# A change to a kernel

A Trainium2 kernel in raw Bass. Each change is traced through the code before it is run; then its result is given, and at the end why.

## The inputs

From the reference program:

~~~python
D_MODEL = 1024
BATCH = 1
SEQ = 512
DEPTH = 2
N_EVEN = (DEPTH + 1) // 2
N_ODD = DEPTH // 2
POOL_WINDOWS = (2, 4, 8, 16)
POOL_GROUPS = 4
POOL_WIDTH = D_MODEL // 2
POOL_GDIM = POOL_WIDTH // POOL_GROUPS
SGU_GROUPS = 4
SGU_WIDTH = D_MODEL // 2
SGU_GDIM = SGU_WIDTH // SGU_GROUPS
SGU_CHUNK = 128
EVEN_IN = POOL_WIDTH + 2 * SGU_WIDTH
EVEN_MIX = POOL_WIDTH + SGU_WIDTH
NSA_HEADS = 8
NSA_KV_GROUPS = 2
NSA_HPG = NSA_HEADS // NSA_KV_GROUPS
NSA_HEAD_DIM = 64
NSA_WIDTH = NSA_HEADS * NSA_HEAD_DIM
NSA_KV_WIDTH = NSA_KV_GROUPS * NSA_HEAD_DIM
CMP_BLOCK = 32
CMP_STRIDE = 16
CMP_HIDDEN = 128
SEL_BLOCK = 64
SEL_TOPK = 16
WINDOW = 512
Q_BLOCK = 128
FORCE_SCORE = 1.0e4
ROPE_THETA = 500000.0
ROPE_DIM = NSA_HEAD_DIM // 4
RET_HEADS = 4
RET_HEAD_DIM = 128
RET_WIDTH = RET_HEADS * RET_HEAD_DIM
RET_CHUNK = 128
RET_THETA = 10000.0
ODD_IN = NSA_WIDTH + 6 * NSA_KV_WIDTH + 3 * NSA_HEADS + 4 * RET_WIDTH
ODD_MIX = NSA_WIDTH + RET_WIDTH
NEG_INF = -1.0e30
SEG = 128
def setup_inputs(seed=0):
    out = dict(first_inputs(seed))
    for name, value in second_inputs(seed + 1).items():
        if name != "x":
            out[name + "_2"] = value
    return out
def setup_inputs(seed=0):
    import zlib
    import numpy as np
    out = dict(_drawn_inputs(seed))
    spreads = {}
    factors = {'ev_sgu_ln_b': 4.5,
     'od_cmp_k_pos': 8.0,
     'attn_norm_2': 3.878,
     'out_norm_dil_2': 5.611,
     'out_norm_fox_2': 5.974,
     'ffn_norm_2': 7.216,
     'b_router_group_2': 8.0,
     'b_router_expert_2': 8.0,
     'final_norm_2': 2.728}
    for name, (base, spread) in spreads.items():
        noise = np.random.default_rng([zlib.crc32(name.encode()), seed]).standard_normal(out[name].shape)
        drawn = base * np.exp(spread * noise) if base else spread * noise
        out[name] = __import__('jax').numpy.asarray(drawn.astype(out[name].dtype))
    for name, factor in factors.items():
        out[name] = (out[name] * factor).astype(out[name].dtype)
    return out
~~~

## The kernel

This version passes the check below. Parts that the changes do not touch are left out, as marked.

~~~python
import numpy as np
from contextlib import ExitStack
# ... lines 3 to 8 stand in the diff
ACT = mybir.ActivationFunctionType
AX = mybir.AxisListType
P = 128
D = 1024
T = 512
MT = T // P
KT = D // P
F = 2816
FT = F // P
EV = 1536
OD = 3352
W2 = 3080
DH = 64
NH = 8
RH, RD = 4, 128
NC, CB, CS = 31, 32, 16
# ... lines 25 to 29 left out
WR = 4096
# ... lines 31 to 34 left out
TW = 640
class Chain:
    def __init__(self, eng, sem, base=0):
        self.eng, self.sem, self.n = eng, sem, base
# ... lines 39 to 43 left out
def program(nc, a, out):
    h2_dram = nc.dram_tensor("h2_rows", [T, D], fp32).ap()
    slot_dram = nc.dram_tensor("expert_rows", [NB * P, D], fp32).ap()
    bias_dram = nc.dram_tensor("distance_bias", [NH, TW], fp32).ap()
    ctx = ExitStack()
    with ctx:
        def sb(name, shape, dt=fp32):
# ... lines 51 to 68 stand in the diff
        ident_b = sb("ident_b", [P, P], bf16)
# ... lines 70 to 74 left out
        PB = ctx.enter_context(nc.psum_tensor("PB", [P, 8, 512], fp32))
        s_const = sem("const_loaded")
        idle = sb("idle", [P, 2])
# ... lines 78 to 93 stand in the diff
                eng.wait_ge(s, v)
            for dst, src in chunks[n]["loads"]:
                eng.dma_start(dst, src).then_inc(ring_full[n % 3], 16)
        shared = {}
        class Sig:
            def __init__(self, name, total):
                if name not in shared:
                    shared[name] = [sem(name), 0]
                self.sem, self.base = shared[name]
                shared[name][1] += total
# ... lines 104 to 112 stand in the diff
                self.xn = Sig("norm_scaled", n)
                self.tr = Sig("norm_transposed", 2 * MT)
# ... lines 115 to 124 stand in the diff
                                             self.src[:, m, c0:c1], ACT.Square,
                                             accum_out=stat[:, 8 * i + m:8 * i + m + 1]).then_inc(self.sq.sem, 1)
                        n += 1
# ... lines 128 to 133 stand in the diff
                for m in range(MT):
                    if self.normed:
                        for i, (c0, c1) in enumerate(self.parts):
                            dve.wait_ge(*self.stats.at(m * np_ + i + 1))
# ... lines 138 to 150 left out
            def evac(self, dve, m):
# ... lines 152 to 164 stand in the diff
                        pe.wait_ge(*self.xn.at((m + 1) * len(self.parts)))
                    else:
                        pe.wait_ge(self.ready[0], self.ready[1](m))
# ... lines 168 to 174 stand in the diff
                        t.then_inc(self.tr.sem, 1)
            def ready_tile(self, m):
                return self.ht.at(2 * (m + 1))
        class Proj:
# ... lines 179 to 193 stand in the diff
                    e = fn(u)[0]
                    cnt[e] += 1
                    self.who.append((e, cnt[e]))
                self.total = cnt
                self.out = {e: Sig("proj_out_" + e, cnt[e]) for e in cnt}
# ... lines 199 to 225 stand in the diff
                        else:
                            nc.vector.tensor_copy(self.dst[:, m, c0:c1], PB[:, (4 + u) % 8, 0:c1 - c0]
                                                  ).then_inc(self.out["dve"].sem, 1)
            def wait_all(self, eng):
                for e in ("act", "dve"):
# ... lines 231 to 240 stand in the diff
                self.rec = Sig("down_rstd", n)
                self.dc = Sig("down_scaled", n)
# ... lines 243 to 267 stand in the diff
                for m in range(MT):
                    nc.scalar.activation(SIL[:, 0:2, :], PB[:, 2 * m:2 * m + 2, :], ACT.Square,
                                         accum_out=stat[:, m:m + 1]).then_inc(self.sq.sem, 1)
                    act.wait_ge(*self.sq.at(m + 1))
# ... lines 272 to 277 stand in the diff
                        nc.vector.tensor_tensor(X[:, m, :], PB[:, 2 * m:2 * m + 2, :].rearrange("p a b -> p (a b)"),
                                                X[:, m, :], ALU.add).then_inc(self.xr.sem, 1)
                    return
                wait_gain(dve, self.gain_row)
# ... lines 282 to 290 left out
            def ready(self):
                return self.xr.sem, lambda m: self.xr.base + m + 1
        class GateUp:
            def __init__(self, name, norm, wg, wu):
                self.norm = norm
                self.gm = Sig("ffn_gate_mm", FT)
                self.um = Sig("ffn_up_mm", FT)
                self.sl = Sig("ffn_silu", FT)
                self.hid = Sig("ffn_hidden", FT + 3)
# ... lines 300 to 355 stand in the diff
        def wait_gain(eng, r):
            eng.wait_ge(s_gain[r % 2], 16 * (r // 2 + 1))
        def load_gain(eng, r):
            src = gain_rows[r].rearrange("(a n) -> a n", a=1).to_broadcast([P, D])
            eng.dma_start(GP[:, r % 2, :], src).then_inc(s_gain[r % 2], 16)
# ... lines 361 to 366 left out
        def zpart(words, shape_str=None, **kw):
# ... lines 368 to 379 left out
        uT = zpart(2 * 512, "p (s t) -> p s t", s=2)
        pscale = zpart(4)
        bnst = zpart(4 * 6, "p (m s) -> p m s", m=4)
        bnag = zpart(4 * 2, "p (m s) -> p m s", m=4)
        s_ev = sem("even_consts")
# ... lines 385 to 393 left out
        e_us = sem("ev_uT")
# ... lines 395 to 402 stand in the diff
            t.then_inc(e_wt, 1)
# ... lines 404 to 438 left out
        def even_act(act):
            act.wait_ge(e_bn, 2 * MT)
            nc.scalar.activation(stat[:, 40:44], bnag[:, :, 1], ACT.Sqrt, bias=stat[:, 61:62], scale=1.0).then_inc(e_sd, 1)
            for g in range(4):
# ... lines 443 to 445 left out
# ... lines 446 to 462 stand in the diff
# ... lines 463 to 482 left out
# ... lines 483 to 496 stand in the diff
        p_od = Proj("od_in", n3, a["od_w_in"][0], OD, Zo, alt)
# ... lines 498 to 511 left out
        cmp_n = []
        c_h = sem("cmp_hidden_mm")
# ... lines 514 to 520 stand in the diff
# ... lines 521 to 532 left out
        decay = BIAS[:, 0:RH, :]
        gnr = BIAS[:, RH, :]
        R_q, R_k, R_v = [ST[:, i * 512:(i + 1) * 512].rearrange("p (m d) -> p m d", m=MT) for i in range(3)]
        RqT, RkT = HT[:, 0, :], HT[:, 1, :]
        Rs = [HT[:, 2 + j, 0:T - j * P] for j in range(MT)]
# ... lines 538 to 544 stand in the diff
# ... lines 545 to 553 left out
            c1 = 6.28125
# ... lines 555 to 619 left out
        def ret_act(act):
# ... lines 621 to 623 left out
            with act.Fori(0, RH) as h:
                for i, dst in enumerate((RqT, RkT)):
                    act.wait_ge(t_mm, h * 2 + i + 1)
                    nc.scalar.activation(dst, PB[:, i, :], ACT.Copy).then_inc(t_ev, 1)
                act.wait_ge(t_y, h + 1)
                nc.scalar.activation(SBI[:, 0, :].rearrange("p (m d) -> p m d", m=MT),
                                     Zo[:, :, bass.ds(h * RD + RG_, RD)], ACT.Silu).then_inc(t_g, 1)
# ... lines 631 to 637 stand in the diff
# ... lines 638 to 718 left out
            def __init__(self, name, pairs, units, staged, kinds):
                self.name, self.pairs, self.units, self.staged = name, pairs, units, staged
                self.NU = len(units)
                self.stg = sem(name + "_staged")
                self.tm = sem(name + "_T_mm")
                self.te = sem(name + "_T")
                self.qk = sem(name + "_scores_mm")
                self.mx = sem(name + "_max")
                self.bi = sem(name + "_biased")
                self.ex = sem(name + "_exp")
                self.tr = sem(name + "_PT_mm")
                self.pa = sem(name + "_PT_even")
                self.pd = sem(name + "_PT_odd")
                self.pv = sem(name + "_out_mm")
                self.sc = sem(name + "_scale")
                self.oe = sem(name + "_out")
                self.nb = sum(u["bias"] is not None for u in units)
# ... lines 736 to 871 left out
            def done(self, eng):
                eng.wait_ge(self.oe, 2 + self.pairs * self.NU)
# ... lines 874 to 912 left out
        def nsa_keys_act(act):
            for k, dst in enumerate(ksT + kwT):
# ... lines 915 to 924 stand in the diff
        lf = sb("lf", [P, MT, NH])
# ... lines 926 to 937 left out
        b_ld = sem("bias_table")
# ... lines 939 to 980 left out
        def bias_dve(dve):
            dve.wait_ge(b_mm, 1)
# ... lines 983 to 992 stand in the diff
        def st2(k, w):
            buf, kk = (ST, k) if k < 8 else (STG, k - 8)
# ... lines 995 to 1015 left out
# ... lines 1016 to 1021 stand in the diff
            pool.wait_ge(g_c, 2)
            pool.wait_ge(s_one, 4)
            p_2.wait_all(pool)
            with pool.Fori(0, 4) as it:
                pool.wait_ge(two.oe, it * two.NU + 2)
                for p in range(2):
# ... lines 1028 to 1030 left out
                    for k, src in enumerate((QA_, KA_, QF_, KF_, VA_, VF_)):
                        dst = st2(6 * p + k, DH + 2 if k in (2, 3) else DH)
                        nc.gpsimd.tensor_copy(dst[:, :, 0:DH], z(src)).then_inc(two.stg, 1)
                    nc.gpsimd.tensor_copy(st2(6 * p + 2, DH + 2)[:, :, DH:DH + 1], h(0)).then_inc(two.stg, 1)
# ... lines 1035 to 1042 stand in the diff
        brt = Zr(36)
# ... lines 1044 to 1047 left out
        L = lambda n: Zr(MT * n).rearrange("p (m n) -> p m n", m=MT)
        gm, g_oh, g_t, g1 = L(1), L(4), L(4), L(1)
# ... lines 1050 to 1214 left out
        Ob = [ST[:, 0:D], ST[:, D:2 * D], Z[:, moe0 + 3 * D:moe0 + 4 * D]]
# ... lines 1216 to 1223 stand in the diff
        m_wd = [sem(f"expert_down_w{s}") for s in range(3)]
# ... lines 1225 to 1410 left out
        def last_act(act):
            for m in range(MT):
# ... lines 1413 to 1416 left out
                nc.scalar.activation(stat[:, 16 + m:17 + m], stat[:, m:m + 1], ACT.Sqrt, bias=stat[:, 60:61],
                                     scale=1.0 / D).then_inc(l_st, 1)
# ... lines 1419 to 1436 left out
        def _(pool):
# ... lines 1438 to 1449 left out
            for dst, src in ((poolA, a["c_poolA"]), (poolB, a["c_poolB"]),
                             (poolW, a["ev_pool_w"][0].rearrange("g c d -> c g d")),
                             (sguW, a["ev_sgu_w"][0].rearrange("g t s -> t g s")),
# ... lines 1453 to 1466 stand in the diff
                             (causal_b[:], a["c_causal"]), (cmask_b[:], a["c_cmask"]), (ident_b[:], a["c_ident"])):
                pool.dma_start(dst, src, allow_slow_non_contiguous=True).then_inc(s_od, 16)
            for dst, src in ((bfr[:], a["b_forget_2"].to_broadcast([P, NH])), (rb[:], a["rel_bias_2"])):
# ... lines 1470 to 1475 stand in the diff
            load_gain(pool, 3)
            nsa.done(pool)
            for dst, src in ((ohot, a["c_onehot"]), (badd, a["c_badd"].to_broadcast([NH, TW]))):
                pool.dma_start(dst, src, allow_slow_non_contiguous=True).then_inc(s_2b, 16)
# ... lines 1480 to 1493 stand in the diff
# ... lines 1494 to 1506 left out
        def _(act):
# ... lines 1508 to 1517 left out
            p_od.take(act, "act")
# ... lines 1519 to 1525 stand in the diff
            d_f1.act(act)
            n5.act(act)
            p_2.take(act, "act")
# ... lines 1529 to 1534 stand in the diff
            last_act(act)
        @block.vector
        def _(dve):
# ... lines 1538 to 1549 left out
            p_od.take(dve, "dve")
# ... lines 1551 to 1567 stand in the diff
            n_y2.dve(dve)
# ... lines 1569 to 1575 left out
        def _(pe):
# ... lines 1577 to 1579 left out
# ... lines 1580 to 1590 stand in the diff
            cmp_pe(pe)
            nsa_keys_pe(pe)
# ... lines 1593 to 1608 stand in the diff
def shape_constants():
# ... lines 1610 to 1619 left out
    decay = np.zeros((P, RH, T), f)
# ... lines 1621 to 1661 left out
~~~

## The check

Each version is built for the chip and then run in the instruction-level simulator with its race detector on. The run must end, and the outputs must be finite and agree with the reference within bounds. A version can fail by a data race, a semaphore race, a deadlock, NaN or inf, wrong values, a read of memory that it has not written, or a refusal by the build. The simulator fills memory that was never written with NaN and refuses most reads of bytes that still belong to an earlier tile.

## Change 1, to the kernel above

~~~diff
--- before.py
+++ after.py
@@ -3,6 +3,7 @@
 import concourse.bass as bass
 from concourse import mybir
 fp32 = mybir.dt.float32
+fp32r = mybir.dt.float32r
 bf16 = mybir.dt.bfloat16
 i32 = mybir.dt.int32
 ALU = mybir.AluOpType
@@ -51,18 +52,26 @@
             return ctx.enter_context(nc.sbuf_tensor(name, shape, dt))
         def sem(name):
             return ctx.enter_context(nc.semaphore(name))
+        OPS_AT = -(-nc.sbuf_base // 32) * 32
+        RING_AT = OPS_AT + 4 * 2 * KT * T
+        sb("arena", [P, 2 * KT * T + 3 * WR])
+        OPS = nc.alloc_sbuf_tensor_at("OPS", [P, 2 * KT, T], fp32, offset=OPS_AT)
+        OPS_R = nc.alloc_sbuf_tensor_at("OPS_R", [P, 2 * KT, T], fp32r, offset=OPS_AT)
+        RING = nc.alloc_sbuf_tensor_at("RING", [P, 3 * WR], fp32, offset=RING_AT)
+        RING_R = nc.alloc_sbuf_tensor_at("RING_R", [P, 3 * WR], fp32r, offset=RING_AT)
+        HT = OPS[:, 0:KT]
+        HTH, HTL = OPS_R[:, 0:KT], OPS_R[:, KT:2 * KT]
+        BIAS = OPS[:, KT:KT + NH]
         X = sb("X", [P, MT, D])
-        HT = sb("HT", [P, KT, T])
         Y = sb("Y", [P, MT, D])
-        RING = sb("RING", [P, 3 * WR])
         Z = sb("Z", [P, MT * OD])
-        BIAS = sb("BIAS", [P, NH, 512])
         ST = sb("ST", [P, 2112])
         WK = sb("WK", [P, 3072])
         PR = WK[:, 0:1024].rearrange("p (s n) -> p s n", s=2)
         SBI = WK[:, 1024:2048].rearrange("p (s n) -> p s n", s=2)
         PTS = WK[:, 2048:3072].rearrange("p (s k n) -> p s k n", s=2, k=4)
         SIL = WK[:, 0:1536].rearrange("p (s n) -> p s n", s=3)
+        RAW = WK[:, 2048:3072].rearrange("p (s n) -> p s n", s=2)
         GP = sb("GP", [P, 2, D])
         ident = sb("ident", [P, P])
         ones = sb("ones", [P, P])
@@ -78,16 +87,44 @@
         s_gains = sem("gains_loaded")
         s_x = sem("x_loaded")
         ring_full = [sem(f"ring_full{i}") for i in range(3)]
+        s_whi = sem("weights_high")
+        s_wlo = sem("weights_low")
         chunks = []
+        HW = WR // 2
+        split_done = {"act": 0, "dve": 0}
         def ring_slot(n):
             return RING[:, (n % 3) * WR:(n % 3 + 1) * WR]
         def arrived(eng, n):
             eng.wait_ge(ring_full[n % 3], chunks[n]["value"])
-        def add_chunk(*loads):
+        def add_chunk(*loads, words=0):
             n = len(chunks)
-            before = chunks[n - 3]["value"] if n >= 3 else 0
-            chunks.append({"loads": loads, "value": before + 16 * len(loads), "done": None})
+            assert len(loads) == 2
+            splits = (chunks[-1]["splits"] if n else 0) + (1 if words else 0)
+            chunks.append({"loads": loads, "value": 32 * (n // 3 + 1), "done": None, "words": words, "splits": splits})
             return n
+        def split_chunk(eng, name, n, it=0):
+            c, o = chunks[n], (n % 3) * WR
+            raw, high = slice(o, o + c["words"]), slice(o + HW, o + HW + c["words"])
+            if name == "act":
+                eng.wait_ge(ring_full[n % 3], it * 32 + c["value"])
+                nc.scalar.activation(RING_R[:, high], RING[:, raw], ACT.Copy).then_inc(s_whi, 1)
+            else:
+                eng.wait_ge(s_whi, it * 3 + c["splits"])
+                nc.vector.tensor_tensor(RING_R[:, raw], RING[:, raw], RING_R[:, high].bitcast(fp32), ALU.subtract).then_inc(s_wlo, 1)
+        def split_to(eng, name, n):
+            for c in range(split_done[name], min(n, len(chunks))):
+                if chunks[c]["words"]:
+                    split_chunk(eng, name, c)
+            split_done[name] = max(n, split_done[name])
+        def wait_split(eng, n, it=0):
+            eng.wait_ge(s_wlo, it * 3 + chunks[n]["splits"])
+        def parts(n):
+            o, w = (n % 3) * WR, chunks[n]["words"]
+            return RING_R[:, o + HW:o + HW + w], RING_R[:, o:o + w]
+        def product(o, x, w, start, stop):
+            nc.tensor.matmul(o, x[0], w[0], start=start, stop=False)
+            nc.tensor.matmul(o, x[0], w[1], start=False, stop=False)
+            return nc.tensor.matmul(o, x[1], w[0], start=False, stop=stop)
         def load_chunk(eng, n):
             if n >= 3:
                 s, v = chunks[n - 3]["done"]
@@ -104,9 +141,11 @@
             def at(self, v):
                 return self.sem, v + self.base
         class Norm:
-            def __init__(self, name, src, ready, parts, gain=None, rows=None, normed=True):
+            def __init__(self, name, src, ready, parts, gain=None, rows=None, normed=True, split=True):
                 self.name, self.src, self.ready, self.parts = name, src, ready, parts
-                self.gain, self.rows, self.normed = gain, rows, normed
+                self.gain, self.rows, self.normed, self.split = gain, rows, normed, split
+                self.raw = Sig("norm_raw", 2 * MT if split else 0)
+                self.hi = Sig("norm_high", 2 * MT if split else 0)
                 n = MT * len(parts) if normed else 0
                 self.stats = Sig("norm_stats", n)
                 self.rec = Sig("norm_rstd", n)
@@ -115,10 +154,8 @@
                 self.ht = Sig("norm_ht", 2 * MT)
                 self.sq = Sig("norm_square", n)
             def act(self, act):
-                if not self.normed:
-                    return
-                n, c = 0, 0
-                for m in range(MT):
+                n = 0
+                for m in range(MT if self.normed else 0):
                     act.wait_ge(self.ready[0], self.ready[1](m))
                     for i, (c0, c1) in enumerate(self.parts):
                         nc.scalar.activation(SIL[:, 0:2, :].rearrange("p a b -> p (a b)")[:, 0:c1 - c0],
@@ -128,6 +165,13 @@
                         act.wait_ge(*self.sq.at(n))
                         nc.scalar.activation(stat[:, 16 + 8 * i + m:17 + 8 * i + m], stat[:, 8 * i + m:8 * i + m + 1],
                                              ACT.Sqrt, bias=stat[:, 60:61], scale=1.0 / (c1 - c0)).then_inc(self.stats.sem, 1)
+                for u in range(2 * MT if self.split else 0):
+                    act.wait_ge(*self.raw.at(u + 1))
+                    nc.scalar.activation(self.place(HTH, u), RAW[:, u % 2, :].rearrange("p (a b) -> p a b", a=4), ACT.Copy
+                                         ).then_inc(self.hi.sem, 1)
+            def place(self, t, u):
+                m, hf = u // 2, u % 2
+                return t[:, 4 * hf:4 * hf + 4, m * P:(m + 1) * P]
             def dve(self, dve):
                 np_ = len(self.parts)
                 nx = 0
@@ -152,13 +196,20 @@
                 for hf in range(2):
                     u = 2 * m + hf
                     dve.wait_ge(*self.tr.at(u + 1))
-                    dst = HT[:, 4 * hf:4 * hf + 4, m * P:(m + 1) * P]
+                    dst = RAW[:, hf, :].rearrange("p (a b) -> p a b", a=4) if self.split else self.place(HT, u)
+                    done = (self.raw if self.split else self.ht).sem
+                    if self.split and m:
+                        dve.wait_ge(*self.ht.at(u - 1))
                     src = PB[:, u % 4, :].rearrange("p (a b) -> p a b", a=4)
                     if self.gain is None:
-                        nc.vector.tensor_copy(dst, src).then_inc(self.ht.sem, 1)
+                        nc.vector.tensor_copy(dst, src).then_inc(done, 1)
                     else:
                         g = gains[:, self.gain, 4 * hf:4 * hf + 4].unsqueeze(2).to_broadcast([P, 4, P])
-                        nc.vector.tensor_tensor(dst, src, g, ALU.mult).then_inc(self.ht.sem, 1)
+                        nc.vector.tensor_tensor(dst, src, g, ALU.mult).then_inc(done, 1)
+                for u in range(2 * m, 2 * m + 2 if self.split else 0):
+                    dve.wait_ge(*self.hi.at(u + 1))
+                    nc.vector.tensor_tensor(self.place(HTL, u), RAW[:, u % 2, :].rearrange("p (a b) -> p a b", a=4),
+                                            self.place(HTH, u).bitcast(fp32), ALU.subtract).then_inc(self.ht.sem, 1)
             def pe(self, pe):
                 for m in range(MT):
                     if self.normed:
@@ -168,7 +219,7 @@
                     for hf in range(2):
                         u = 2 * m + hf
                         if u >= 4:
-                            pe.wait_ge(*self.ht.at(u - 3))
+                            pe.wait_ge(*(self.raw if self.split else self.ht).at(u - 3))
                         for k in range(4):
                             t = nc.tensor.transpose(PB[:, u % 4, k * P:(k + 1) * P],
                                                     Y[:, m, (4 * hf + k) * P:(4 * hf + k + 1) * P], ident[:])
@@ -179,15 +230,17 @@
             def __init__(self, name, norm, w, width, dst, fn):
                 self.name, self.norm, self.dst, self.fn = name, norm, dst, fn
                 self.cols = [(c, min(c + 512, width)) for c in range(0, width, 512)]
-                self.mm = Sig("proj_mm", MT * len(self.cols))
+                self.mm = Sig("proj_mm", (MT + 1) * len(self.cols))
                 w_v = w.rearrange("(k p) n -> p k n", p=P)
                 self.n0 = len(chunks)
                 for j, (c0, c1) in enumerate(self.cols):
                     wd = c1 - c0
-                    n = len(chunks)
-                    dst_ = ring_slot(n)[:, 0:KT * wd].rearrange("p (k n) -> p k n", k=KT)
-                    add_chunk((dst_, w_v[:, :, c0:c1]))
-                    chunks[n]["done"] = self.mm.at(MT * (j + 1))
+                    for hf in range(2):
+                        n = len(chunks)
+                        dst_ = ring_slot(n)[:, 0:4 * wd].rearrange("p (k n) -> p k n", k=4)
+                        add_chunk((dst_[:, 0:2], w_v[:, 4 * hf:4 * hf + 2, c0:c1]),
+                                  (dst_[:, 2:4], w_v[:, 4 * hf + 2:4 * hf + 4, c0:c1]), words=4 * wd)
+                        chunks[n]["done"] = self.mm.at((MT + 1) * j + (1 if hf == 0 else MT + 1))
                 self.who = []
                 cnt = {"act": 0, "dve": 0}
                 for u in range(MT * len(self.cols)):
@@ -199,27 +252,32 @@
             def pe(self, pe):
                 for j, (c0, c1) in enumerate(self.cols):
                     wd = c1 - c0
-                    w = ring_slot(self.n0 + j)[:, 0:KT * wd].rearrange("p (k n) -> p k n", k=KT)
-                    arrived(pe, self.n0 + j)
-                    for m in range(MT):
-                        u = MT * j + m
-                        if j == 0:
-                            pe.wait_ge(*self.norm.ready_tile(m))
-                        if u >= 8:
-                            e, v = self.who[u - 8]
-                            pe.wait_ge(*self.out[e].at(v))
-                        for k in range(KT):
-                            t = nc.tensor.matmul(PB[:, (4 + u) % 8, 0:wd], HT[:, k, m * P:(m + 1) * P], w[:, k, :],
-                                                 start=(k == 0), stop=(k == KT - 1))
-                        t.then_inc(self.mm.sem, 1)
+                    for hf in range(2):
+                        n = self.n0 + 2 * j + hf
+                        wait_split(pe, n)
+                        wh, wl = [x.rearrange("p (k n) -> p k n", k=4) for x in parts(n)]
+                        for m in range(MT):
+                            u = MT * j + m
+                            if j == 0:
+                                pe.wait_ge(*self.norm.ready_tile(m))
+                            if u >= 8 and hf == 0:
+                                e, v = self.who[u - 8]
+                                pe.wait_ge(*self.out[e].at(v))
+                            for k in range(4):
+                                c = slice(m * P, (m + 1) * P)
+                                t = product(PB[:, (4 + u) % 8, 0:wd], (HTH[:, 4 * hf + k, c], HTL[:, 4 * hf + k, c]),
+                                            (wh[:, k], wl[:, k]), start=(hf + k == 0), stop=(hf == 1 and k == 3))
+                            if hf == 1 or m == MT - 1:
+                                t.then_inc(self.mm.sem, 1)
             def take(self, eng, name):
                 for j, (c0, c1) in enumerate(self.cols):
+                    split_to(eng, name, self.n0 + 2 * j + 4)
                     for m in range(MT):
                         u = MT * j + m
                         e, func = self.fn(u)
                         if e != name:
                             continue
-                        eng.wait_ge(*self.mm.at(u + 1))
+                        eng.wait_ge(*self.mm.at((MT + 1) * j + m + 2))
                         if name == "act":
                             nc.scalar.activation(self.dst[:, m, c0:c1], PB[:, (4 + u) % 8, 0:c1 - c0], func
                                                  ).then_inc(self.out["act"].sem, 1)
@@ -231,10 +289,13 @@
                     if self.total[e]:
                         eng.wait_ge(*self.out[e].at(self.total[e]))
         class Down:
-            def __init__(self, name, nk, w, gain_row, src_ready):
-                self.name, self.nk, self.gain_row, self.src_ready = name, nk, gain_row, src_ready
+            def __init__(self, name, nk, w, gain_row, ready_k=None, ffn=None):
+                self.name, self.nk, self.gain_row, self.ready_k, self.ffn = name, nk, gain_row, ready_k, ffn
+                self.NJ = nk // 2
+                self.xhi = Sig("hidden_high", self.NJ if ffn else 0)
+                self.xlo = Sig("hidden_low", self.NJ if ffn else 0)
                 n = 0 if gain_row is None else MT
-                self.free = Sig("down_chunk", (nk + 3) // 4 - 1)
+                self.free = Sig("down_chunk", self.NJ - 1)
                 self.mm = Sig("down_mm", 1)
                 self.sq = Sig("down_square", n)
                 self.st = Sig("down_stats", n)
@@ -243,25 +304,46 @@
                 self.xr = Sig("down_x", MT)
                 w_v = w.rearrange("(k p) n -> p k n", p=P)
                 self.n0 = len(chunks)
-                self.ks = [(k, min(k + 4, nk)) for k in range(0, nk, 4)]
-                for j, (k0, k1) in enumerate(self.ks):
+                for j in range(self.NJ):
                     n = len(chunks)
-                    dst_ = ring_slot(n)[:, 0:(k1 - k0) * D].rearrange("p (k n) -> p k n", n=D)
-                    add_chunk((dst_, w_v[:, k0:k1, :]))
-                    chunks[n]["done"] = self.free.at(j + 1) if j < len(self.ks) - 1 else self.mm.at(1)
-            def pe(self, pe, src):
-                self.src_ready(pe)
-                for j, (k0, k1) in enumerate(self.ks):
-                    w = ring_slot(self.n0 + j).rearrange("p (k n) -> p k n", n=D)
-                    arrived(pe, self.n0 + j)
-                    for k in range(k0, k1):
+                    dst_ = ring_slot(n)[:, 0:2 * D].rearrange("p (k n) -> p k n", n=D)
+                    add_chunk(*((dst_[:, k], w_v[:, 2 * j + k, :]) for k in range(2)), words=2 * D)
+                    chunks[n]["done"] = self.free.at(j + 1) if j < self.NJ - 1 else self.mm.at(1)
+            def pe(self, pe):
+                for j in range(self.NJ):
+                    wait_split(pe, self.n0 + j)
+                    wh, wl = [x.rearrange("p (k n) -> p k n", n=D) for x in parts(self.n0 + j)]
+                    if self.ffn:
+                        pe.wait_ge(*self.xlo.at(j + 1))
+                    for kk in range(2):
+                        k = 2 * j + kk
+                        if not self.ffn:
+                            self.ready_k(pe, k)
                         for m in range(MT):
                             for hf in range(2):
-                                t = nc.tensor.matmul(PB[:, 2 * m + hf, :], src[:, k, m * P:(m + 1) * P],
-                                                     w[:, k - k0, hf * 512:(hf + 1) * 512],
-                                                     start=(k == 0), stop=(k == self.nk - 1))
-                    t.then_inc((self.free if j < len(self.ks) - 1 else self.mm).sem, 1)
+                                c, w = slice(m * P, (m + 1) * P), slice(hf * 512, (hf + 1) * 512)
+                                t = product(PB[:, 2 * m + hf, :], (HTH[:, k % KT, c], HTL[:, k % KT, c]),
+                                            (wh[:, kk, w], wl[:, kk, w]), start=(k == 0), stop=(k == self.nk - 1))
+                    t.then_inc((self.free if j < self.NJ - 1 else self.mm).sem, 1)
+            def split_hidden(self, eng, name, j):
+                f, o = self.ffn, 2 * (j % 4)
+                z = Z[:, 2 * j * 512:(2 * j + 2) * 512].rearrange("p (a t) -> p a t", a=2)
+                if name == "act":
+                    eng.wait_ge(*f.hid.at(3 + 2 * j + 2))
+                    eng.wait_ge(*(f.um.at(FT) if j < 4 else self.free.at(j - 3)))
+                    nc.scalar.activation(HTH[:, o:o + 2, :], z, ACT.Copy).then_inc(self.xhi.sem, 1)
+                else:
+                    eng.wait_ge(*self.xhi.at(j + 1))
+                    nc.vector.tensor_tensor(HTL[:, o:o + 2, :], z, HTH[:, o:o + 2, :].bitcast(fp32), ALU.subtract).then_inc(self.xlo.sem, 1)
+            def splits(self, eng, name):
+                if self.ffn:
+                    self.split_hidden(eng, name, 0)
+                for j in range(self.NJ):
+                    if self.ffn and j + 1 < self.NJ:
+                        self.split_hidden(eng, name, j + 1)
+                    split_to(eng, name, self.n0 + j + 3)
             def act(self, act):
+                self.splits(act, "act")
                 if self.gain_row is None:
                     return
                 act.wait_ge(*self.mm.at(1))
@@ -272,6 +354,7 @@
                     nc.scalar.activation(stat[:, 16 + m:17 + m], stat[:, m:m + 1], ACT.Sqrt,
                                          bias=stat[:, 60:61], scale=1.0 / D).then_inc(self.st.sem, 1)
             def dve(self, dve):
+                self.splits(dve, "dve")
                 if self.gain_row is None:
                     dve.wait_ge(*self.mm.at(1))
                     for m in range(MT):
@@ -300,56 +383,51 @@
                 self.n0 = len(chunks)
                 g_v = wg.rearrange("(k p) n -> p k n", p=P)
                 u_v = wu.rearrange("(k p) n -> p k n", p=P)
-                for c in range(FT // 2):
+                for c in range(FT):
                     n = len(chunks)
-                    s = ring_slot(n).rearrange("p (t k n) -> p t k n", t=2, k=KT)
-                    add_chunk((s[:, 0], g_v[:, :, c * 256:(c + 1) * 256]), (s[:, 1], u_v[:, :, c * 256:(c + 1) * 256]))
-                    chunks[n]["done"] = self.um.at(2 * (c + 1))
+                    s = ring_slot(n)[:, 0:HW].rearrange("p (t k n) -> p t k n", t=2, k=KT)
+                    add_chunk((s[:, 0], g_v[:, :, c * P:(c + 1) * P]), (s[:, 1], u_v[:, :, c * P:(c + 1) * P]), words=HW)
+                    chunks[n]["done"] = self.um.at(c + 1)
+            def all_tiles(self, eng, tile):
+                with eng.Fori(0, FT // 3) as it:
+                    for k in range(3):
+                        tile(it, k)
+                for k in range(FT - FT // 3 * 3):
+                    tile(FT // 3, k)
             def pe(self, pe):
                 pe.wait_ge(*self.norm.ready_tile(MT - 1))
                 def tile(it, k):
-                    n = self.n0 + k // 2
-                    if k % 2 == 0:
-                        base = chunks[n]["value"]
-                        pe.wait_ge(ring_full[n % 3], it * 32 + base)
-                    pe.wait_ge(*self.hid.at(it * 6 + (k + 1)))
-                    s = ring_slot(n).rearrange("p (t k n) -> p t k n", t=2, k=KT)
+                    n = self.n0 + k
+                    wait_split(pe, n, it)
+                    pe.wait_ge(*self.hid.at(it * 3 + (k + 1)))
+                    wh, wl = [x.rearrange("p (t k n) -> p t k n", t=2, k=KT) for x in parts(n)]
                     for t in range(2):
                         for kk in range(KT):
-                            x = nc.tensor.matmul(PB[:, 2 * (k % 3) + t, :], s[:, t, kk, (k % 2) * P:(k % 2 + 1) * P],
-                                                 HT[:, kk, :], start=(kk == 0), stop=(kk == KT - 1))
+                            x = product(PB[:, 2 * k + t, :], (wh[:, t, kk], wl[:, t, kk]), (HTH[:, kk, :], HTL[:, kk, :]),
+                                        start=(kk == 0), stop=(kk == KT - 1))
                         x.then_inc((self.gm if t == 0 else self.um).sem, 1)
-                with pe.Fori(0, FT // 6) as it:
-                    for k in range(6):
-                        tile(it, k)
-                for k in range(FT - FT // 6 * 6):
-                    tile(FT // 6, k)
+                self.all_tiles(pe, tile)
             def act(self, act):
+                split_to(act, "act", self.n0 + 2)
                 def tile(it, k):
-                    act.wait_ge(*self.gm.at(it * 6 + (k + 1)))
-                    act.wait_ge(*self.hid.at(it * 6 + (k + 1)))
-                    nc.scalar.activation(SIL[:, k % 3, :], PB[:, 2 * (k % 3), :], ACT.Silu).then_inc(self.sl.sem, 1)
-                with act.Fori(0, FT // 6) as it:
-                    for k in range(6):
-                        tile(it, k)
-                for k in range(FT - FT // 6 * 6):
-                    tile(FT // 6, k)
+                    act.wait_ge(*self.gm.at(it * 3 + (k + 1)))
+                    act.wait_ge(*self.hid.at(it * 3 + (k + 1)))
+                    nc.scalar.activation(SIL[:, k, :], PB[:, 2 * k, :], ACT.Silu).then_inc(self.sl.sem, 1)
+                    split_chunk(act, "act", self.n0 + k + 2, it)
+                self.all_tiles(act, tile)
+                split_done["act"] = self.n0 + FT + 2
             def dve(self, dve):
+                split_to(dve, "dve", self.n0 + 2)
                 dve.sem_inc(self.hid.sem, 3)
                 Zt = Z[:, 0:FT * 512].rearrange("p (j t) -> p j t", t=512)
                 def tile(it, k):
-                    dve.wait_ge(*self.sl.at(it * 6 + (k + 1)))
-                    dve.wait_ge(*self.um.at(it * 6 + (k + 1)))
-                    dst = Zt[:, bass.ds(it * 6 + k, 1), :] if not isinstance(it, int) else Zt[:, 6 * it + k:6 * it + k + 1, :]
-                    nc.vector.tensor_tensor(dst.rearrange("p a t -> p (a t)"), PB[:, 2 * (k % 3) + 1, :],
-                                            SIL[:, k % 3, :], ALU.mult).then_inc(self.hid.sem, 1)
-                with dve.Fori(0, FT // 6) as it:
-                    for k in range(6):
-                        tile(it, k)
-                for k in range(FT - FT // 6 * 6):
-                    tile(FT // 6, k)
-            def done(self, eng):
-                eng.wait_ge(*self.hid.at(3 + FT))
+                    split_chunk(dve, "dve", self.n0 + k + 2, it)
+                    dve.wait_ge(*self.sl.at(it * 3 + (k + 1)))
+                    dve.wait_ge(*self.um.at(it * 3 + (k + 1)))
+                    nc.vector.tensor_tensor(Zt[:, bass.ds(it * 3 + k, 1), :].rearrange("p a t -> p (a t)"),
+                                            PB[:, 2 * k + 1, :], SIL[:, k, :], ALU.mult).then_inc(self.hid.sem, 1)
+                self.all_tiles(dve, tile)
+                split_done["dve"] = self.n0 + FT + 2
         gain_rows = [a["ln_mix_post"][0], a["ln_ffn_post"][0], a["ln_mix_post"][1], a["ln_ffn_post"][1],
                      a["ffn_norm_2"][0], a["final_norm_2"]]
         s_gain = [sem("gain_row0"), sem("gain_row1")]
@@ -395,8 +473,11 @@
         e_mx = sem("ev_mixed_mm")
         e_ya = sem("ev_pool_out")
         e_yb = sem("ev_sgu_out")
+        e_hi = sem("ev_high")
+        e_lo = sem("ev_low")
+        mixed = Y[:].rearrange("p m n -> p (m n)").rearrange("p (k t) -> p k t", k=KT)
         def even_pe(pe):
-            pe.wait_ge(s_ev, 16 * 9)
+            pe.wait_ge(s_ev, 16 * 8)
             p_ev.wait_all(pe)
             for g in range(4):
                 t = nc.tensor.transpose(PB[:, 0, g * P:(g + 1) * P], sguW[:, g, :], ident[:])
@@ -446,17 +527,29 @@
                 nc.scalar.activation(diffT[:, g % 2, :], PB[:, 1 + g % 2, :], ACT.Copy).then_inc(e_ds, 1)
                 if g >= 1:
                     act.wait_ge(e_pm, g)
-                    nc.scalar.activation(HT[:, g - 1, :], PB[:, 3 + (g - 1) % 2, :], ACT.Copy,
+                    nc.scalar.activation(mixed[:, g - 1, :], PB[:, 3 + (g - 1) % 2, :], ACT.Copy,
                                          scale=pscale[:, g - 1:g]).then_inc(e_ya, 1)
             act.wait_ge(e_pm, 4)
-            nc.scalar.activation(HT[:, 3, :], PB[:, 4, :], ACT.Copy, scale=pscale[:, 3:4]).then_inc(e_ya, 1)
+            nc.scalar.activation(mixed[:, 3, :], PB[:, 4, :], ACT.Copy, scale=pscale[:, 3:4]).then_inc(e_ya, 1)
+            for g in range(4):
+                act.wait_ge(e_ya, g + 1)
+                nc.scalar.activation(HTH[:, g, :], mixed[:, g, :], ACT.Copy).then_inc(e_hi, 1)
             for g in range(4):
                 act.wait_ge(e_um, g + 1)
                 if g >= 2:
                     act.wait_ge(e_yb, g - 1)
                 nc.scalar.activation(uT[:, g % 2, :], PB[:, 5, :], ACT.Copy).then_inc(e_us, 1)
+                if g >= 1:
+                    even_high(act, g + 3)
+            even_high(act, 7)
+        def even_high(act, k):
+            act.wait_ge(e_yb, k - 3)
+            nc.scalar.activation(HTH[:, k, :], mixed[:, k, :], ACT.Copy).then_inc(e_hi, 1)
+        def even_low(dve, k):
+            dve.wait_ge(e_hi, k + 1)
+            nc.vector.tensor_tensor(HTL[:, k, :], mixed[:, k, :], HTH[:, k, :].bitcast(fp32), ALU.subtract).then_inc(e_lo, 1)
         def even_dve(dve):
-            dve.wait_ge(s_ev, 16 * 9)
+            dve.wait_ge(s_ev, 16 * 8)
             dve.wait_ge(*p_ev.out["act"].at(p_ev.total["act"]))
             for m in range(MT):
                 nc.vector.bn_stats(bnst[:, m, :], Ze[:, m, 1024:1536]).then_inc(e_bn, 1)
@@ -483,14 +576,18 @@
             for g in range(4):
                 dve.wait_ge(e_us, g + 1)
                 dve.wait_ge(e_mx, g + 1)
-                nc.vector.tensor_tensor(HT[:, 4 + g, :], PB[:, 6 + g % 2, :], uT[:, g % 2, :], ALU.mult).then_inc(e_yb, 1)
-        def even_done(eng):
-            eng.wait_ge(e_ya, 4)
-            eng.wait_ge(e_yb, 4)
-        d_ev = Down("ev_out", KT, a["ev_w_out"][0], 0, even_done)
+                nc.vector.tensor_tensor(mixed[:, 4 + g, :], PB[:, 6 + g % 2, :], uT[:, g % 2, :], ALU.mult).then_inc(e_yb, 1)
+                even_low(dve, g)
+            for k in range(4, KT):
+                even_low(dve, k)
+        def even_ready(eng, k):
+            eng.wait_ge(e_lo, k + 1)
+            if k == 0:
+                eng.wait_ge(e_yb, 4)
+        d_ev = Down("ev_out", KT, a["ev_w_out"][0], 0, even_ready)
         n2 = Norm("n2", X, d_ev.ready(), [(0, D)], gain=2)
         f0 = GateUp("ffn0", n2, a["ffn_w_gate"][0], a["ffn_w_up"][0])
-        d_f0 = Down("ffn0_down", FT, a["ffn_w_down"][0], 1, f0.done)
+        d_f0 = Down("ffn0_down", FT, a["ffn_w_down"][0], 1, ffn=f0)
         n3 = Norm("n3", X, d_f0.ready(), [(0, D)], gain=1)
         Zo = Z[:, 0:MT * OD].rearrange("p (m n) -> p m n", m=MT)
         alt = lambda u: ("dve", None) if u % 2 == 0 else ("act", ACT.Copy)
@@ -514,7 +611,8 @@
         for i, w in enumerate(("od_cmp_k_w1", "od_cmp_v_w1")):
             n = len(chunks)
             dst_ = RING[0:DH, (n % 3) * WR:(n % 3 + 1) * WR].rearrange("p (l n) -> p l n", l=CB)
-            cmp_n.append(add_chunk((dst_, a[w][0].rearrange("(l p) n -> p l n", p=DH))))
+            w_v = a[w][0].rearrange("(l p) n -> p l n", p=DH)
+            cmp_n.append(add_chunk(*((dst_[:, l:l + CB // 2], w_v[:, l:l + CB // 2]) for l in (0, CB // 2))))
             chunks[n]["done"] = (c_h, i + 1)
         s_od = sem("odd_consts")
         r_ch = sem("rope_chain")
@@ -538,7 +636,7 @@
         Rc = PR[:, 0, :].rearrange("p (m d) -> p m d", m=MT)
         Rsq = PR[:, 1, :].rearrange("p (m d) -> p m d", m=MT)
         def angles_dve(dve):
-            dve.wait_ge(s_od, 16 * 11)
+            dve.wait_ge(s_od, 16 * 10)
             ch = Chain(dve, r_ch)
             ang, kk, t1 = [SIL[:, i, 0:MT * 72] for i in range(3)]
             v = lambda x: x.rearrange("p (m n) -> p m n", m=MT)
@@ -631,7 +729,9 @@
                 act.wait_ge(t_c, h * 5 + 5)
                 nc.scalar.activation(stat[:, 48:52], stat[:, 44:48], ACT.Sqrt, bias=stat[:, 61:62], scale=1.0 / RD
                                      ).then_inc(t_sd, 1)
+        s_ret = sem("decay_loaded")
         def ret_dve(dve):
+            dve.wait_ge(s_ret, 32)
             dve.sem_inc(t_c, 1)
             dve.sem_inc(t_y, 1)
             with dve.Fori(0, RH) as h:
@@ -915,10 +1015,10 @@
                 act.wait_ge(k_mm, k + 1)
                 nc.scalar.activation(dst, PB[0:DH, k, :], ACT.Copy).then_inc(k_ev, 1)
         n_y1 = Norm("y1", Y, (nsa.oe, lambda m: 2 + nsa.pairs * nsa.NU), [(0, D)], normed=False)
-        d_od = Down("od_out", KT, a["od_w_out"][0], 2, lambda eng: eng.wait_ge(*n_y1.ready_tile(MT - 1)))
+        d_od = Down("od_out", KT, a["od_w_out"][0], 2, lambda eng, k: eng.wait_ge(*n_y1.ready_tile(MT - 1)))
         n4 = Norm("n4", X, d_od.ready(), [(0, D)], gain=3)
         f1 = GateUp("ffn1", n4, a["ffn_w_gate"][1], a["ffn_w_up"][1])
-        d_f1 = Down("ffn1_down", FT, a["ffn_w_down"][1], 3, f1.done)
+        d_f1 = Down("ffn1_down", FT, a["ffn_w_down"][1], 3, ffn=f1)
         n5 = Norm("n5", X, d_f1.ready(), [(0, D)], gain=4)
         Z2 = Z[:, 0:MT * W2].rearrange("p (m n) -> p m n", m=MT)
         p_2 = Proj("in2", n5, a["w_in_2"][0], W2, Z2, alt)
@@ -983,10 +1083,15 @@
             for k, (c0, c1) in enumerate(((0, 512), (512, TW))):
                 nc.vector.tensor_tensor(brow[:, c0:c1], PB[0:NH, 6 + k, 0:c1 - c0], badd[:, c0:c1], ALU.add).then_inc(b_sb, 1)
         b_rev = sem("bias_turned")
-        bias_raw = ST[:, 0:4 * T].rearrange("p (h t) -> p h t", h=4)
-        def bias_turn_dve(dve, half):
-            dve.wait_ge(b_ld, 16 * (half + 1))
-            nc.vector.tensor_copy(BIAS[:, 4 * half:4 * half + 4, :], bias_raw[:, :, T - 1::-1]).then_inc(b_rev, 1)
+        bias_raw = [x.rearrange("p (h t) -> p h t", h=4) for x in (ST[:, 0:4 * T], WK[:, 1024:1024 + 4 * T])]
+        def load_bias(pool, half):
+            src = bass.AP(bias_dram.tensor, half * 4 * TW, [[1, P], [TW, 4], [1, T]])
+            pool.dma_start(bias_raw[half], src).then_inc(b_ld, 16)
+        def bias_turn_dve(dve):
+            dve.wait_ge(*p_2.mm.at((MT + 1) * len(p_2.cols)))
+            for half in range(2):
+                dve.wait_ge(b_ld, 16 * (half + 1))
+                nc.vector.tensor_copy(BIAS[:, 4 * half:4 * half + 4, :], bias_raw[half][:, :, T - 1::-1]).then_inc(b_rev, 1)
         def st2(k, w):
             return STG[:, k * 264:k * 264 + MT * w].rearrange("p (m d) -> p m d", m=MT)
         STG = sb("STG", [P, 12 * 264 - 2112])
@@ -1016,6 +1121,7 @@
         v_free = sem("two_v_free")
         def two_pool(pool):
             pool.wait_ge(nsa.tm, 8)
+            pool.wait_ge(b_rev, 1)
             for p in range(2):
                 nc.gpsimd.memset(st2(6 * p + 2, DH + 2)[:, :, DH + 1:DH + 2], 1.0).then_inc(s_one, 1)
                 nc.gpsimd.memset(st2(6 * p + 3, DH + 2)[:, :, DH:DH + 1], 1.0).then_inc(s_one, 1)
@@ -1035,8 +1141,8 @@
                     nc.gpsimd.tensor_copy(st2(6 * p + 3, DH + 2)[:, :, DH + 1:DH + 2], h(1)).then_inc(two.stg, 1)
         two.n_pool = 16
         n_y2 = Norm("y2", Y, (two.oe, lambda m: 2 + two.pairs * two.NU), [(0, 512), (512, D)], gain=5)
-        d_2 = Down("out2", KT, a["w_out_2"][0], None, lambda eng: eng.wait_ge(*n_y2.ready_tile(MT - 1)))
-        n6 = Norm("n6", X, d_2.ready(), [(0, D)], rows=GP[:, 0, :])
+        d_2 = Down("out2", KT, a["w_out_2"][0], None, lambda eng, k: eng.wait_ge(*n_y2.ready_tile(MT - 1)))
+        n6 = Norm("n6", X, d_2.ready(), [(0, D)], rows=GP[:, 0, :], split=False)
         o_ = [0]
         Zr = lambda words: (Z[:, o_[0]:o_[0] + words], o_.__setitem__(0, o_[0] + words))[0]
         wrt = Zr(KT * 36).rearrange("p (k n) -> p k n", k=KT)
@@ -1216,8 +1322,8 @@
         Hs, Hh, HhT = [WK[:, i * 768:(i + 1) * 768].rearrange("p (s n) -> p s n", s=3) for i in range(3)]
         assert moe0 + 4 * D <= MT * OD, moe0
         idc = sb("idx_col", [P, 3], i32)
-        ht_flat = HT[:].rearrange("p k n -> p (k n)")
-        bias_flat = BIAS[:].rearrange("p k n -> p (k n)")
+        ht_flat = HT.rearrange("p k n -> p (k n)")
+        bias_flat = BIAS.rearrange("p k n -> p (k n)")
         EGU = [RING[:, 0:4096], RING[:, 4096:8192], ht_flat]
         EDW = [RING[:, 8192:10240], RING[:, 10240:12288], bias_flat[:, 0:2048]]
         m_w = [sem(f"expert_gate_up_w{s}") for s in range(3)]
@@ -1453,14 +1559,12 @@
                              (lng, a["ev_sgu_ln_g"].to_broadcast([P, 512])),
                              (lnb, a["ev_sgu_ln_b"].to_broadcast([P, 512])),
                              (sgub[0:1, :], a["ev_sgu_b"].rearrange("a g t -> a (g t)")),
-                             (pscale, a["ev_pool_scale"][0].rearrange("(k p) -> p k", p=P)),
-                             (decay, a["c_decay"])):
+                             (pscale, a["ev_pool_scale"][0].rearrange("(k p) -> p k", p=P))):
                 pool.dma_start(dst, src, allow_slow_non_contiguous=True).then_inc(s_ev, 16)
             load_gain(pool, 0)
             load_gain(pool, 1)
             for dst, src in ((posi[:], a["positions"][0].rearrange("(m p) -> p m", p=P)),
                              (invf[:], a["c_invf"].to_broadcast([P, 72])), (cvalid[:], a["c_cvalid"]),
-                             (gnr, a["od_ret_gn_g"].to_broadcast([P, 512])),
                              (cmpw2[:, 0, :], a["od_cmp_k_w2"][0]), (cmpw2[:, 1, :], a["od_cmp_v_w2"][0]),
                              (cmpos[:, 0, :], a["od_cmp_k_pos"][0].rearrange("l d -> d l")),
                              (cmpos[:, 1, :], a["od_cmp_v_pos"][0].rearrange("l d -> d l")),
@@ -1470,6 +1574,9 @@
                 pool.dma_start(dst, src, allow_slow_non_contiguous=True).then_inc(s_2, 16)
             pool.wait_ge(*d_ev.xr.at(MT))
             load_gain(pool, 2)
+            pool.wait_ge(*p_od.mm.at((MT + 1) * len(p_od.cols)))
+            pool.dma_start(decay, a["c_decay"]).then_inc(s_ret, 16)
+            pool.dma_start(gnr, a["od_ret_gn_g"].to_broadcast([P, 512])).then_inc(s_ret, 16)
             ret_pool(pool)
             nsa_pool(pool)
             pool.wait_ge(*d_f0.xr.at(MT))
@@ -1480,14 +1587,13 @@
             pool.wait_ge(b_sb, 2)
             pool.dma_start(bias_dram[:, :], brow).then_inc(b_dr, 16)
             pool.wait_ge(b_dr, 16)
-            for half in range(2):
-                src = bass.AP(bias_dram.tensor, half * 4 * TW, [[1, P], [TW, 4], [1, T]])
-                pool.dma_start(bias_raw, src).then_inc(b_ld, 16)
-                pool.wait_ge(b_rev, half + 1)
+            load_bias(pool, 0)
             pool.wait_ge(*d_od.xr.at(MT))
             load_gain(pool, 4)
             pool.wait_ge(*d_f1.xr.at(MT))
             load_gain(pool, 5)
+            pool.wait_ge(*n5.ready_tile(MT - 1))
+            load_bias(pool, 1)
             two_pool(pool)
             two.done(pool)
             for dst, src in ((wrt[:, :, 0:4], a["w_router_group_2"][0].rearrange("(k p) n -> p k n", p=P)),
@@ -1519,7 +1625,9 @@
             ret_act(act)
             cmp_act(act)
             nsa_keys_act(act)
+            split_to(act, "act", d_od.n0 + 2)
             nsa.act(act)
+            n_y1.act(act)
             d_od.act(act)
             n4.act(act)
             f1.act(act)
@@ -1529,6 +1637,7 @@
             forget_act(act)
             two.act(act)
             n_y2.act(act)
+            d_2.act(act)
             n6.act(act)
             router_act(act)
             moe_act(act)
@@ -1551,17 +1660,17 @@
             rope_dve(dve, ch)
             ret_dve(dve)
             cmp_dve(dve)
+            split_to(dve, "dve", d_od.n0 + 2)
             nsa.dve(dve)
             bias_dve(dve)
             n_y1.dve(dve)
             d_od.dve(dve)
-            bias_turn_dve(dve, 0)
             n4.dve(dve)
-            bias_turn_dve(dve, 1)
             f1.dve(dve)
             d_f1.dve(dve)
             n5.dve(dve)
             p_2.take(dve, "dve")
+            bias_turn_dve(dve)
             forget_dve(dve)
             dve.wait_ge(b_rev, 2)
             two.dve(dve)
@@ -1580,11 +1689,10 @@
             n1.pe(pe)
             p_ev.pe(pe)
             even_pe(pe)
-            d_ev.pe(pe, HT)
+            d_ev.pe(pe)
             n2.pe(pe)
             f0.pe(pe)
-            Zt = Z[:, 0:FT * 512].rearrange("p (j t) -> p j t", t=512)
-            d_f0.pe(pe, Zt)
+            d_f0.pe(pe)
             n3.pe(pe)
             p_od.pe(pe)
             ret_pe(pe)
@@ -1593,16 +1701,16 @@
             nsa.pe(pe)
             bias_pe(pe)
             n_y1.pe(pe)
-            d_od.pe(pe, HT)
+            d_od.pe(pe)
             n4.pe(pe)
             f1.pe(pe)
-            d_f1.pe(pe, Zt)
+            d_f1.pe(pe)
             n5.pe(pe)
             p_2.pe(pe)
             forget_pe(pe)
             two.pe(pe)
             n_y2.pe(pe)
-            d_2.pe(pe, HT)
+            d_2.pe(pe)
             n6.pe(pe)
             router_pe(pe)
             moe_pe(pe)
~~~

### Trace

1. Hunks in order.
- `fp32r` is added. HT, BIAS and RING become views of one `arena`: OPS holds HTH (old HT) and HTL (old BIAS), RING has an fp32r twin, and RAW is WK[2048:3072].
- Chunks carry `words`. ACT writes a high half and DVE a low half, counted by `s_whi` and `s_wlo`; `product` issues three matmuls.
- Norm gains `raw` and `hi`. Proj splits each column block into two chunks, with 5 `mm` per block.
- Down uses two k per chunk and splits the hidden rows by `xhi` and `xlo`. GateUp uses one tile per chunk, in threes.
- The even block writes `mixed` in Y, then HTH/HTL, with `e_hi` and `e_lo`.
- cmp chunks take two loads. decay and gnr load later under `s_ret`; `s_ev` and `s_od` totals drop by one each.
- Bias loading moves to two buffers, ST and WK[1024:3072], under `b_ld`, turned after `p_2`.
- The engine blocks are reordered to match.

2. Space. The old HT, BIAS and RING take 16384 + 16384 + 49152 bytes per partition. `arena` takes 4*(8192 + 12288) = 81920, the same sum. `RING_AT` is OPS_AT + 32768, so OPS ends where RING starts.

3. Is a ring chunk ever reused while a split is pending? A load waits for `done` of n-3, a PE signal, and PE has waited `s_wlo` for that chunk. ACT waits `ring_full`, and DVE waits `s_whi` before `RING_R[:, raw]` is overwritten in place. Each counter has one incrementing engine. All words used in `product` were written through an fp32r view. Closed.

4. GateUp counts. FT = 22: seven trips of three, then tile 21 at it = 7. Chunks n0 and n0+1 are split first; trip 0 splits n0+2 to n0+4, a middle trip (it = 3) n0+11 to n0+13, and the tail n0+23. `split_done` becomes n0+24. The last two belong to Down with words 2*D = 2048 = HW, so the loop operand fits. PE tile k needs chunk k, split at DVE tile k-2; chunk k+2 loads after `um` k. No cycle.

5. Proj counts. Per block: one `mm` after half 0, four in half 1. `take` waits 5j+m+2, as it should. In `take` j, chunk n0+2j+3 loads after `mm` 5j+1, which needs outputs of block j-2, already evacuated. For p_od's last block, j = 6, wd = 280, words = 1120, below HW. No cycle.

6. Down with `ffn`. At j = 4 ACT waits `free` 1, so HTH pair 0 has been consumed; at j = 10 it waits `free` 7, which covers j = 6. Does PE overwrite bank 1 while DVE still reads it for tile 21? PE waits `xlo` 1, incremented by a DVE instruction behind tile 21's. The Trainium skill's tensor-engine page calls the DVE queue strict FIFO, which closes this.

7. Norm. RAW[hf] is rewritten at u >= 2 after `ht` u-1, which counts unit u-2's subtraction; ACT's read precedes that through `hi`. PE reuses a bank after `raw` u-3. ACT finishes all statistics before waiting `raw`, and those need only `self.src` and `sq`.

8. Even block. ACT at g = 1 waits `e_yb` 1 after raising `e_us` to 2. DVE's `even_low` 0 to 3 need `e_hi` 1 to 4, raised before the `uT` loop. PE's order between `e_um` and `e_mx` is left out. `even_ready` at k = 0 waits `e_yb` 4, which implies `e_us` 4 and so the earlier ACT reads of the banks.

9. Constants. `s_ev`: poolA, poolB, poolW, sguW, lng, lnb, sgub, pscale = 8. `s_od`: posi, invf, cvalid, two cmpw2, two cmpos, two masks and ident_b = 10. `s_ret` has two DMAs and its wait is for the full 32, so no partial count is trusted. decay is loaded after all of p_od's `mm`, when HTL is free.

10. Bias buffers. Half 0 goes to ST after `nsa.done`; `two_pool` now waits `b_rev` 1 before touching ST. Half 1 goes to WK[1024:3072] after `n5.ready_tile(3)`, by which time n5's RAW reads are over. BIAS is written after all `p_2.mm`, so PE is through with HTL. The memory itself is ordered on the printed lines.

11. Bias semaphore. Before, the pool did load, then `pool.wait_ge(b_rev, half + 1)`, so DMA 1 was issued only after DVE had met `b_ld` 16. That wait has been removed. Now the pool runs `load_bias(pool, 0)`, waits `d_od.xr`, `d_f1.xr` and `n5.ready_tile(MT - 1)`, then `load_bias(pool, 1)`. Does any of these imply that DMA 0 has completed? `d_od.xr`, `d_f1.xr` and n5's `ht` come from DVE instructions that precede `bias_turn_dve`; none waits `b_ld`. The only waits on `b_ld` printed are in `bias_turn_dve`: 16, then 32.

12. Consequence. Both DMAs add 16 to `b_ld` and nothing orders DMA 1's increments after DMA 0's. DVE's wait for 16 can be met by part of DMA 0 and part of DMA 1, or by DMA 1 alone. The skill's DMA page states that two DMAs in flight sharing a semaphore can let such a wait pass early, and that the same queue does not order completions. The long time between the two issues makes the mixture unlikely in practice, but it supplies no happens-before edge. A detector that works on ordering rather than on time reports this.

13. Contrast with other shared semaphores. `s_gain` parity 0 loads row 4 after `d_od.xr`, whose DVE producers passed `wait_gain` for row 2; `ring_full` reloads follow PE's use. Those have the edge that `b_ld` now lacks.

14. Left out: MoE's waits for `bias_flat`, now also HTL during `d_2`, and whether `forget_act` touches WK. No verdict rests on them.

15. Weighing. The arithmetic, counts and splits hold. The one fault on printed lines is `b_ld`: the first of two waits can be met by either DMA's increments, on every schedule as an ordering matter. The forecast is a semaphore race reported at `dve.wait_ge(b_ld, 16 * (half + 1))`; some doubt remains over whether the detector treats same-queue DMAs as ordered.

Verdict before the run: it fails with a semaphore race (chance of passing: 24 in 100).

### Result

The version failed with a semaphore race.

~~~text
SemaphoreRace: DVE (I-3578) waits for semaphore $196 bias_table >= 16, which can be met by Pool (I-622) (incremented it to 16) and also by Pool (I-628) (incremented it to 32): on hardware the wait may pass after either.
~~~

## Trying a fix

Steps 11 and 12 found this. The message's `bias_table` >= 16 is DVE's first wait in `bias_turn_dve`; Pool's 16 and 32 are the two `load_bias` DMAs. The repair can order the second DMA after the first's completion, for which Pool's own wait before `load_bias(pool, 1)` suffices.

~~~diff
--- before.py
+++ after.py
@@ -1594,4 +1594,5 @@
             load_gain(pool, 5)
             pool.wait_ge(*n5.ready_tile(MT - 1))
+            pool.wait_ge(b_ld, 16)
             load_bias(pool, 1)
             two_pool(pool)
~~~

With only the first DMA issued, `b_ld` reaches 16 only when that DMA has completed, so the second DMA's increments come after all those that DVE's first wait counts. The new wait needs nothing from DVE and adds no cycle; both buffers and both DVE counts stay. The remaining risk is a fault that this one hid: in the left-out forget or MoE code, WK or the old BIAS area may be used under an ordering that no longer suffices. Chance of passing: 77 in 100.

The patched version passed the check.

The run confirms that Pool's wait, met only by the first load's full 16, puts the second load's increments after those that DVE first counts; the patched version was not run on a chip. This cures the fault. It gives up only the overlap of the two loads, and both buffers of change 1 and the late turning stay. The risk named over the left-out forget and MoE code did not show in this run.

## Why change 1 failed

Where two DMAs increment one semaphore, an increment that a wait did not count is safe only when it is ordered after the wait, or after the increments that the wait counted. The message applies this rule, and the Trainium skill's DMA page gives its ground. Before change 1 the first case held through `pool.wait_ge(b_rev, half + 1)`. On a chip harm is possible but improbable, since `d_od`, `n4`, `f1`, `d_f1` and `n5` lie between the loads; not run.

The trace in hindsight. The forecast was right. Step 11 decided it, and the message confirms the pair and the value 16.

Step 12 is partly false: "or by DMA 1 alone". Both loads go to 128 partitions, so by the DMA page's rule each uses all 16 engines, and an engine's increment is strongly ordered after its earlier writes. DMA 1's sixteen increments therefore imply DMA 0's. "nothing orders DMA 1's increments after DMA 0's" holds across engines, and that is what the race turns on; only on one and the same engine is DMA 1's increment later. The mixture in step 12 stands: some engines may have posted twice while others have posted none.

Step 15's doubt about same-queue DMAs is settled for this wait: the checker does not count the increments of these two DMAs as ordered. Step 14's left-out lines raised no fault in the run of the patched version.

To carry over. When a change removes the wait between two DMAs that increment one semaphore, check that the second DMA is still issued after the consumer's wait for the first count, or after the first DMA's full count has been waited for; otherwise only a wait for the full sum is safe.
